# A change to a kernel

A Trainium2 kernel in raw Bass. Each change is traced through the code before it is run; then its result is given, and at the end why.

## The inputs

From the reference program:

~~~python
D_MODEL = 2048
BATCH = 1
SEQ = 256
DEPTH = 1
MIX_WIDTH = D_MODEL
POOL_WIDTH = MIX_WIDTH // 2
POOL_WINDOWS = (2, 4, 8, 16)
POOL_GROUP = POOL_WIDTH // len(POOL_WINDOWS)
ATTN_WIDTH = MIX_WIDTH - POOL_WIDTH
HEAD_DIM = 128
N_HEADS = ATTN_WIDTH // HEAD_DIM
DILATED_PATTERNS = ((128, 1), (512, 4), (2048, 16))
MAX_WINDOW = max(w for w, _ in DILATED_PATTERNS)
Q_BLOCK = 128
IN_WIDTH = POOL_WIDTH + 3 * ATTN_WIDTH
D_FF = 4 * D_MODEL
NORM_EPS = 1e-6
N_MEM = 256
D_MIX = D_MODEL
D_DELTA = D_MIX // 2
D_CONV = D_MIX - D_DELTA
DN_HEADS = 8
DN_HEAD_DIM = D_DELTA // DN_HEADS
DN_CONV_W = 4
DN_CHUNK = 64
CF_CONV_W = 31
XA_HEADS = 4
XA_HEAD_DIM = D_MODEL // XA_HEADS
D_FF_2 = 4 * D_MODEL
EPS = 1e-6
D_IN = 4 * D_DELTA + 2 * DN_HEADS + 2 * D_CONV
_drawn_inputs = setup_inputs
def setup_inputs(seed=0):
    out = dict(first_inputs(seed))
    for name, value in second_inputs(seed + 1).items():
        if name != "x":
            out[name + "_2"] = value
    return out
def setup_inputs(seed=0):
    import zlib
    import numpy as np
    out = dict(_drawn_inputs(seed))
    spreads = {}
    factors = {'norm_mix_g_2': 3.596,
     'dn_norm_g_2': 8.0,
     'cf_dw_b_2': 3.221,
     'cf_ln_g_2': 20.3,
     'cf_ln_b_2': 23.556,
     'norm_xa_g_2': 8.0,
     'norm_mem_g_2': 8.0,
     'norm_mlp_g_2': 12.62,
     'norm_final_g_2': 22.649}
    for name, (base, spread) in spreads.items():
        noise = np.random.default_rng([zlib.crc32(name.encode()), seed]).standard_normal(out[name].shape)
        drawn = base * np.exp(spread * noise) if base else spread * noise
        out[name] = __import__('jax').numpy.asarray(drawn.astype(out[name].dtype))
    for name, factor in factors.items():
        out[name] = (out[name] * factor).astype(out[name].dtype)
    return out
~~~

## The kernel

This version passes the check below. Parts that the changes do not touch are left out, as marked.

~~~python
from contextlib import ExitStack
import numpy as np
import concourse.bass as bass
from concourse import mybir
F32 = mybir.dt.float32
F32R = mybir.dt.float32r
ACT = mybir.ActivationFunctionType
ALU = mybir.AluOpType
AX_X = mybir.AxisListType.X
P = 128
T = 256
TT = T // P
D = 2048
KT = D // P
FF = 4 * D
HALF = FF // 2
HK = HALF // P
EPS = 1e-6
COLS = 1024
BANK = 512
STEP = 2
# ... lines 22 to 25 left out
HEADS = 8
HD = 128
CHUNK = 64
WINDOWS = (2, 4, 8, 16)
GROUP = 256
# ... lines 31 to 34 left out
XHD = D // XHEADS
# ... lines 36 to 47 left out
    own = i[:, None] // SIDE == i[None, :] // SIDE
# ... lines 49 to 70 left out
class Own:
    def __init__(self, eng, sem):
        self.eng, self.sem, self.n = eng, sem, 0
    def mark(self, ins):
        self.n += 1
        ins.then_inc(self.sem, 1)
    def wait(self):
        self.eng.wait_ge(self.sem, self.n)
def build(nc, x, mem, vectors, squares, alibi, pool_avg, w_in, pool_w, pool_scale, w_out, w_up, w_down,
          final_g, w_in2, a_log, dt_bias, w_out2, wq, wk, wv, wo, w1, w2, final_g2, out):
    ctx = ExitStack()
    with ctx:
        def sem(name):
            return ctx.enter_context(nc.semaphore(name))
# ... lines 85 to 87 left out
        def at(name, shape, where, dtype=F32):
            return nc.alloc_sbuf_tensor_at(name, shape, dtype, offset=base + int(where * KB))
        X = at("residual", [P, TT, D], 0)
        HHI = at("stationary_hi", [P, KT, T], 16, F32R)
        HLO = at("stationary_lo", [P, KT, T], 32, F32R)
# ... lines 93 to 95 left out
        SQ = at("squares", [P, 5, P], 112)
        VEC = at("vectors", [P, 4, P], 117.5)
# ... lines 98 to 104 left out
        A0 = 121.5
        IDENT, TRI, SAME, NEGMASK, ONES = (SQ[:, n, :] for n in range(5))
        NORMS = 10
        ss = small("ss", [P, TT * NORMS])
# ... lines 109 to 134 left out
        LAST = at("last_columns", [P, TT, COLS], A0 + 64)
        ZEROS = at("zeros", [P, T], A0 + 80)
        PROJ = at("proj", [P, 4, TT, COLS], A0 + 0)
        U_ROWS, Q_ROWS, K_ROWS, V_ROWS = (PROJ[:, n] for n in range(4))
        QT = at("q_t", [P, HEADS, T], A0 + 32)
        KTT = at("k_t", [P, HEADS, T], A0 + 40)
        POOLW = at("pool_w", [P, len(WINDOWS), 2, GROUP], A0 + 48)
        POOLA = at("pool_avg", [P, len(WINDOWS), TT, T], A0 + 56)
        DT = at("pooled_t", [P, HEADS, T], A0 + 64)
        NS = P + T
        S1 = at("scores", [P, 2, NS], A0 + 72)
# ... lines 146 to 152 stand in the diff
        def slot(n):
            return A0 + 8 * n
        def rows_at(name, n):
# ... lines 156 to 227 left out
        ps = ctx.enter_context(nc.psum_tensor("ps", [P, 8, BANK], F32))
# ... lines 229 to 232 left out
        tables_landed = sem("tables_landed")
# ... lines 234 to 259 left out
        vec_ready = sem("vec_ready")
        halves_ready = sem("halves_ready")
        sq_done = sem("sq_done")
        rstd_ready = sem("rstd_ready")
        turned = sem("turned")
        ht_hi = sem("ht_hi")
        ht_lo = sem("ht_lo")
# ... lines 267 to 274 left out
        pool_own = sem("pool_own")
        qt_ready = sem("qt_ready")
        kt_ready = sem("kt_ready")
# ... lines 278 to 284 stand in the diff
        probs_turned = sem("probs_turned")
        pt_ready = sem("pt_ready")
        attended = sem("attended")
        y_attn = sem("y_attn")
        y_ready = sem("y_ready")
# ... lines 290 to 374 left out
        xpt = sem("xpt")
        xnormed = sem("xnormed")
        xatt = sem("xatt")
# ... lines 378 to 384 stand in the diff
        S_KV, P_KV = S_IN2 + 6 * PS, P_IN2 + 6
        S_OUT2, P_OUT2 = S_KV + 4 * PS, P_KV + 4
        S_Q, P_Q = S_OUT2 + 2 * PS, P_OUT2 + 2
        S_O, P_O = S_Q + 2 * PS, P_Q + 2
        S_MLP2, P_MLP2 = S_O + 2 * PS, P_O + 2
        GROUPS = [0, 1] * ((P_IN2 + 4) // 2) + [0, 0] + [0, 0, 1, 0] + [1, 0] * 3 + [0, 1] * HALF_PASSES
# ... lines 391 to 396 left out
        (H_IN, H_OUT, H_MLP, H_IN2, H_MEM, H_OUT2, H_XQ, H_XO, H_MLP2) = range(9)
        M_ROUNDS = [("m", q) for q in range(16)]
        ROUNDS = (["aq", "ak", (H_MLP, 0), (H_MLP, 1)] + M_ROUNDS[:8] + [(H_IN2, 0), (H_IN2, 1), "cq", "ck", "bq", "cv", "bv", "mm0", "mm1", "gl", "xk0", "xk1",
                  (H_XQ, 0), (H_XQ, 1), (H_MLP2, 0), (H_MLP2, 1)] + M_ROUNDS[8:])
        ALL, FIRST, SECOND = (0, 1, 2, 3), (0, 1), (2, 3)
        BY_POOL = {(H_MLP, 1): SECOND, (H_IN2, 1): SECOND, (H_XQ, 1): SECOND, (H_MLP2, 1): SECOND, "cq": SECOND, "ck": SECOND, "cv": SECOND,
                   "bq": ALL, "bv": SECOND, "mm0": SECOND, "mm1": SECOND, "gl": SECOND, "xk0": ALL, "xk1": ALL}
        BLOCKS = {"aq": (RT, RS_U), "ak": (RT, RS_U), (H_IN2, 0): (RT_IN2, RS_IN2), (H_IN2, 1): (RT_IN2, RS_IN2), "bq": (RT_BQ, RS_BQ),
                  "bv": (RT_BV, RS_BV), "mm0": (RT_M, RS_M[0]), "mm1": (RT_M, RS_M[1]), "gl": (RT_7, RS_U), "xk0": (RT_XQ, RS_XQ), "xk1": (RT_7, RS_U), (H_XQ, 0): (RT_XQ, RS_XQ), (H_XQ, 1): (RT_XQ, RS_XQ)}
        RT_AFTER = {"mm1": "mm0", "ak": "aq", (H_MLP, 0): "ak", (H_MLP, 1): (H_MLP, 0), ("m", 0): (H_MLP, 1), (H_IN2, 1): (H_IN2, 0), "cq": ("m", 7),
                    "ck": "cq", "cv": "ck", "bv": "cv", "xk1": "gl", (H_XQ, 0): "xk0", (H_XQ, 1): (H_XQ, 0), (H_MLP2, 0): "bv", (H_MLP2, 1): (H_MLP2, 0),
                    ("m", 8): (H_MLP2, 1)}
        RS_AFTER = {"ak": "aq", (H_MLP, 1): (H_MLP, 0), ("m", 0): (H_MLP, 1), (H_IN2, 1): (H_IN2, 0), "cq": ("m", 7), "ck": "cq", "bq": "ck",
                    "cv": "bq", "xk1": "gl", (H_XQ, 0): "xk0", (H_XQ, 1): (H_XQ, 0), (H_MLP2, 0): "cv", (H_MLP2, 1): (H_MLP2, 0), ("m", 8): (H_MLP2, 1)}
# ... lines 411 to 417 stand in the diff
            return ROUNDS[:ROUNDS.index(name) + 1]
        def turns(name):
            return TT * sum(n not in M_ROUNDS for n in upto(name))
# ... lines 421 to 429 left out
        def wait_used(eng, name):
# ... lines 431 to 438 left out
            elif name in ("aq", "ak"):
                eng.wait_ge((qt_ready, kt_ready)[name == "ak"], 1)
# ... lines 441 to 444 left out
            else:
                h, half = name
                eng.wait_ge(ht_hi, KT * h + KT // 2 * (half + 1))
                eng.wait_ge(ht_lo, KT * h + KT // 2 * (half + 1))
# ... lines 449 to 472 left out
            tokens = [i for i in ALL if i not in BY_POOL.get(name, ())]
            move(eng, name, tokens, hidden_landed, moved(name)[0] - 64 * len(tokens))
        def move_by_pool(eng, name):
# ... lines 476 to 482 stand in the diff
        def gain(k):
            return VEC[:, k // P, k % P:k % P + 1]
        def rstd_of(n, t):
            return rstd[:, TT * n + t:TT * n + t + 1]
        def tap(j, c):
            return VEC[:, 1, j * QK_TILES + c:j * QK_TILES + c + 1]
        def dw_vec(n, c):
            k = CONV * QK_TILES + n * HEADS + c
            return VEC[:, 1, k:k + 1]
# ... lines 492 to 497 stand in the diff
            return ps[:, bank, 0:PAIRS * SIDE].rearrange("p (u c) -> p u c", c=SIDE)
        block = ctx.enter_context(nc.Block())
        @block.sync
        def _(sp):
# ... lines 502 to 507 left out
            def load_pass(s0, w, c0, first=0, behind=None, move=None):
# ... lines 509 to 512 left out
            def load_x(n, first, end):
                cols = slice(first * P, end * P)
                sp.dma_start(X[:, :, cols], x.rearrange("(t p) d -> p t d", p=P)[:, :, cols]).then_inc(x_landed[n], 16)
            def load_mlp(m, s0, p_m, h, up, down):
                rows = down.rearrange("(h s j p) n -> h s p j n", h=2, j=STEP, p=P)
                for half in range(2):
                    h0, p0, q0 = s0 + half * HALF_STEPS, p_m + half * HALF_PASSES, 8 * m + 4 * half
                    for p in range(4):
                        c0 = half * HALF + p * COLS
# ... lines 522 to 578 left out
            sp.dma_start(out[0:P, 0:COLS], X[:, 0, 0:COLS]).then_inc(out_landed, 16)
            sp.wait_ge(last_final, 3)
            sp.dma_start(out[P:T, COLS:COLS + BANK], LAST[:, 1, 0:BANK]).then_inc(out_landed, 16)
            for c in range(2):
                sp.wait_ge(early_final, 3 + c)
                sp.dma_start(out[P:T, c * BANK:(c + 1) * BANK], X[:, 1, c * BANK:(c + 1) * BANK]).then_inc(out_landed, 16)
            sp.wait_ge(out_landed, 16 * 6)
        @block.gpsimd
        def _(pool):
            own = Own(pool, pool_own)
            pool.memset(halves[:], -0.5).then_inc(halves_ready, 1)
            pool.wait_ge(hi_ready, NRAW)
# ... lines 591 to 596 stand in the diff
            def root(n, width, power=None, times=None):
                cols = slice(TT * n, TT * n + TT)
                power = halves[:, 0:TT] if power is None else power
                pool.wait_ge(sq_done, TT * (n + 1))
                own.mark(pool.tensor_scalar(ms[:, cols], ss[:, cols], 1.0 / width, EPS, ALU.mult, ALU.add))
                own.wait()
                pool.wait_ge(halves_ready, 2)
                last = pool.tensor_tensor(rstd[:, cols], ms[:, cols], power, ALU.pow)
                if times is not None:
                    own.mark(last)
                    own.wait()
# ... lines 608 to 616 stand in the diff
            move_by_pool(pool, (H_MLP, 1))
            root(N_MLP, D, minus_ones[:])
            pool.wait_ge(at_lo, TT * 8)
            pool.wait_ge(at_hi, TT * 8)
            pool.dma_start(GB[:], final_g.partition_broadcast(P)).then_inc(final_landed, 16)
            move_by_pool(pool, (H_IN2, 1))
# ... lines 623 to 627 left out
            pool.dma_start(out.rearrange("(t p) d -> p t d", p=P), X[:]).then_inc(parked, 16)
# ... lines 629 to 639 left out
            own.wait()
            for n in range(2):
                own.mark(pool.tensor_tensor(l2r[:, n, :], l2[:, n, :], halves[:, 0:U16], ALU.pow))
            own.wait()
# ... lines 644 to 647 left out
            pool.dma_start(DEC[:], scratch.partition_broadcast(P)).then_inc(gates_landed, 16)
# ... lines 649 to 651 left out
            pool.wait_ge(ht_hi, KT * (H_MEM + 1))
            pool.wait_ge(ht_lo, KT * (H_MEM + 1))
# ... lines 654 to 661 left out
            own.wait()
            pool.tensor_tensor(orst[:], osum[:], halves[:, 0:U16], ALU.pow).then_inc(orst_ready, 1)
            pool.wait_ge(c31_done, 1)
            pool.dma_start(X[:], out.rearrange("(t p) d -> p t d", p=P)).then_inc(x_back, 16)
# ... lines 666 to 675 left out
            pool.dma_start(GB[:], final_g2.partition_broadcast(P)).then_inc(final_landed, 16)
# ... lines 677 to 681 left out
            for t in range(TT):
                col = slice(TT * N_F2 + t, TT * N_F2 + t + 1)
                part = ss_part[:, t:t + 1]
                own.wait()
# ... lines 686 to 693 left out
        def _(pe):
# ... lines 695 to 702 left out
            def turn8(src, half, group):
                turn_tiles(src, KT // 2 * half, KT // 2 * (half + 1), group)
# ... lines 705 to 714 left out
            def step(s, hi, lo, k, p, first, last, between=None):
                if s >= NSPLIT:
                    pe.wait_ge(hi_ready, s + 1)
                    pe.wait_ge(lo_ready, s + 1)
                slot, low, group = s % NSPLIT, s % NRAW, GROUPS[p]
                before = [n for n in range(p) if GROUPS[n] == group]
                for t, o_free in enumerate((out0, out1)):
                    if t and between:
                        between()
                    if first and before:
                        pe.wait_ge(o_free, before[-1] + 1)
                    if s < NSPLIT:
                        mm = as_it_comes(s, t)
                        continue
                    for j in range(STEP):
                        xh = hi[:, k + j, t * P:(t + 1) * P]
                        xl = lo[:, k + j, t * P:(t + 1) * P]
                        for c in range(2):
                            o = ps[:, 4 * group + 2 * t + c, :]
                            pe.matmul(o, xh, WHI[:, slot, j, c * BANK:(c + 1) * BANK], start=first and j == 0, stop=False)
                            pe.matmul(o, xh, WLO[:, low, j, c * BANK:(c + 1) * BANK], start=False, stop=False)
                        for c in range(2):
                            o = ps[:, 4 * group + 2 * t + c, :]
                            mm = pe.matmul(o, xl, WHI[:, slot, j, c * BANK:(c + 1) * BANK], start=False, stop=last and j == STEP - 1)
                    if last and t == 0:
                        mm.then_inc(t0_done, 1)
                mm.then_inc(w_used, 1)
# ... lines 742 to 787 left out
            def gemm_pass(s0, p, during=None, h=None):
                for k in range(PS):
                    if during:
                        during(k, 0)
                    if h is not None and s0 + k >= NSPLIT:
                        stationary(h, STEP * (k + 1))
                    step(s0 + k, HHI, HLO, STEP * k, p, k == 0, k == PS - 1,
                         between=(lambda k=k: during(k, 1)) if during else None)
            def mlp(m, s_m, p_m, h):
                pe.wait_ge(ht_lo, KT * h + KT // 2)
                for half in range(2):
                    s0, p0, a0 = s_m + half * HALF_STEPS, p_m + half * HALF_PASSES, TT * (8 * m + 4 * half)
# ... lines 800 to 822 left out
            def during_wq_in(k, j):
# ... lines 824 to 826 left out
                elif (k, j) == (6, 0):
                    pe.wait_ge(ht_lo, KT * H_IN + KT)
                    vec_turn()
                elif (k, j) == (7, 1):
                    pe.wait_ge(vec_ready, 2)
                elif (k, j) == (2, 0):
                    pe.wait_ge(x_landed[0], 32)
                    pe.wait_ge(ht_lo, KT * H_IN + KT // 2)
# ... lines 835 to 869 left out
            def during_u(k, j):
# ... lines 871 to 882 left out
                if (k, j) == (PS - 1, 0):
                    pe.wait_ge(y_attn, HEADS)
                    pe.wait_ge(y_ready, 1)
                    turn8(lambda k, t: Q_ROWS[:, t, k * P:(k + 1) * P], 0, 0)
            gemm_pass(S_IN + PS, P_IN + 1)
            gemm_pass(S_IN + 2 * PS, P_IN + 2)
            pe.wait_ge(qt_ready, 1)
# ... lines 890 to 918 stand in the diff
                    for c in range(HEADS):
                        last = pe.transpose(ps[:, 4 * group + 2 * t + c // 4, (c % 4) * P:(c % 4 + 1) * P], src[:, c, t * P:(t + 1) * P], IDENT)
                last.then_inc(done, 1)
# ... lines 922 to 1120 left out
            def xattend(h, b0):
                pe.wait_ge(xpt, h + 1)
                for d in range(XDT):
                    c0 = (h % 2) * XHD + d * P
# ... lines 1125 to 1166 left out
        def _(act):
            own = Own(act, act_own)
            def split_next(s):
                s += 1
                if s >= S_END:
                    return
                act.wait_ge(raw_landed[s % NRAW], 16 * (s // NRAW + 1))
                if s >= NSPLIT:
                    act.wait_ge(w_used, s - NSPLIT + 1)
                act.activation(WHI[:, s % NSPLIT], RAW[:, s % NRAW], ACT.Copy).then_inc(hi_ready, 1)
# ... lines 1177 to 1179 left out
            def split_turned(h, g, half, group):
                split_tiles(h, g, KT // 2 * half, KT // 2 * (half + 1), group)
# ... lines 1182 to 1195 left out
            def left(s_end, p, t, dst, func=ACT.Copy, norm=None):
# ... lines 1197 to 1201 left out
                scale = 1.0
                if norm is not None:
                    act.wait_ge(rstd_ready, norm + 1)
                    scale = rstd_of(norm, t)
# ... lines 1206 to 1209 left out
            def mlp(m, s_m, p_m, norm, h, g_of):
                for half in range(2):
                    s0, p0, q0 = s_m + half * HALF_STEPS, p_m + half * HALF_PASSES, 8 * m + 4 * half
# ... lines 1213 to 1217 left out
                    for k in range(AHEAD, HALF_STEPS + AHEAD):
# ... lines 1219 to 1229 left out
                        elif m == 1 and half == 1 and k == HALF_STEPS - HK // STEP + 4:
                            for t, o in enumerate((out0, out1)):
                                act.wait_ge(o, p0 + 5)
                                act.activation(LAST[:, t, :], X[:, t, 0:COLS], ACT.Square,
                                               accum_out=ss[:, TT * N_F2 + t:TT * N_F2 + t + 1]).then_inc(last_sq, 1)
            def probs(h):
# ... lines 1236 to 1238 left out
                act.activation(S1[:, s, P:NS], S1[:, s, P:NS], ACT.Exp, bias=nmax[:, s, 1:2], accum_out=den[:, h, 1:2]).then_inc(probs_ready, 1)
            def turned_probs(h):
# ... lines 1241 to 1244 left out
                act.activation(PT1[:, s, :], ps[:, 2 + s, 0:NS], ACT.Copy).then_inc(pt_ready, 1)
            act.dma_start(X[:, :, 0:T], x.rearrange("(t p) d -> p t d", p=P)[:, :, 0:T]).then_inc(x_landed[0], 16)
            act.wait_ge(halves_ready, 1)
            act.activation(table_warm[:], halves[:, 0:1], ACT.Copy)
            act.wait_ge(vec_ready, 1)
            split_tiles(H_IN, lambda k: G_IN + k, 0, STEP, 1)
            act.wait_ge(first_landed, 16)
            act.activation(WHI[:, 0, 0], RAW[:, 0, 0], ACT.Copy).then_inc(first_hi, 1)
            act.wait_ge(raw_landed[0], 16)
            act.activation(WHI[:, 0, 1], RAW[:, 0, 1], ACT.Copy).then_inc(hi_ready, 1)
            split_tiles(H_IN, lambda k: G_IN + k, STEP, 2 * STEP, 1)
            for n in range(4):
                for k in range(PS):
# ... lines 1258 to 1268 left out
                    elif n in (1, 2) and k == 5:
                        wait_landed(act, ("aq", "ak")[n - 1])
                        act.activation((QT, KTT)[n - 1][:].rearrange("p h (j r) -> p h j r", r=SIDE),
                                       RS_U[:].rearrange("p t i m r -> p m (t i) r"), ACT.Copy).then_inc((qt_ready, kt_ready)[n - 1], 1)
# ... lines 1273 to 1278 left out
                    if (n, k) == (3, 6):
                        act.wait_ge(y_attn, HEADS)
                        for t in range(TT):
                            act.activation(QT[:, 4 * t:4 * t + 4, :].rearrange("p h t -> p (h t)"), Q_ROWS[:, t, :], ACT.Square,
                                           accum_out=ss[:, TT * N_ATT + t:TT * N_ATT + t + 1]).then_inc(sq_done, 1)
                    elif (n, k) == (3, 7):
                        split_turned(H_OUT, lambda k: G_OUT + k, 0, 0)
            ahead(S_OUT)
            left(S_IN + 4 * PS, P_IN + 3, 0, U_ROWS[:, 0, :], norm=N_IN)
            for n in range(2):
# ... lines 1289 to 1304 stand in the diff
            mlp(0, S_MLP, P_MLP, N_MLP, H_MLP, G_MLP)
            act.wait_ge(ba_landed, 16)
            act.activation(BAW[:, :, 0:NBA], BARAW[:], ACT.Copy).then_inc(ba_split, 1)
            flat_low = ps[:, 0:4, :].rearrange("p b n -> p (b n)")
            flat_high = ps[:, 4:8, :].rearrange("p b n -> p (b n)")
            def conv_load(n):
# ... lines 1311 to 1314 left out
                act.activation(CIN[:, :, CONV - 1:].rearrange("p c (j r) -> p c j r", r=SIDE), RS[:].rearrange("p t i m r -> p m (t i) r"), ACT.Copy).then_inc(cin_ready, 1)
# ... lines 1316 to 1318 left out
            def back_store(n, dst):
                wait_landed(act, ("bq", None, "bv")[n])
                act.activation(dst[:, 0, :].rearrange("p (h i c) -> p h i c", h=HEADS, c=SIDE),
                               (RS_BQ, None, RS_BV)[n][:, :, 0].rearrange("p i h c -> p h i c"), ACT.Copy).then_inc(sec0, 1)
            def conv_store(dst, group):
                act.wait_ge(conv_back, 1)
                act.activation(dst[:, 0, :], ps[:, 4 * group:4 * group + 2, :].rearrange("p b n -> p (b n)"), ACT.Copy).then_inc(sec0, 1)
            def square_heads(n, src):
# ... lines 1327 to 1330 left out
                act.activation(SQT[:].rearrange("p t h d -> p (t h d)"), src.rearrange("p t d -> p (t d)"), ACT.Square).then_inc(l2_sq, 1)
            for k in range(AHEAD, PS):
                split_next(S_IN2 + k)
                if k == 1:
                    act.wait_ge(out1, P_IN2)
# ... lines 1336 to 1341 left out
            for k in range(PS):
# ... lines 1343 to 1345 left out
                elif k == 1:
# ... lines 1347 to 1351 left out
                    act.activation(sp_e[:], sp_e[:], ACT.Exp, scale=-1.0).then_inc(spe_ready, 1)
                elif k == 3:
                    conv_load(0)
                elif k == 5:
                    act.wait_ge(gate_summed, 1)
                    act.activation(egl[:].rearrange("p (t b) h -> p b t h", b=2), ps[:, 0:2, 32:48].rearrange("p b (t h) -> p b t h", h=HEADS), ACT.Exp)
                    act.activation(gcs[:].rearrange("p t h -> p (t h)"), ps[:, 0, 0:U16], ACT.Copy).then_inc(gcs_ready, 1)
# ... lines 1359 to 1530 left out
            def xprobs_of(h, b0):
# ... lines 1532 to 1535 left out
                for q in range(TT):
                    last = act.activation(PX[:, s, q, :], ps[:, b0 + s, q * T:(q + 1) * T], ACT.Exp, bias=nmax[:, s, q:q + 1],
                                          scale=float(XHD) ** -0.5, accum_out=den[:, h, q:q + 1])
# ... lines 1539 to 1575 left out
            act.activation(QXT[:, 8:16, :].rearrange("p k t -> p (k t)"), flat_low, ACT.Copy).then_inc(kx_ready, 1)
# ... lines 1577 to 1593 left out
            def square_last(t, c):
                act.wait_ge(last_added, 2 * t + c + 1)
                act.activation(ps[:, 2 * t + c, :], X[:, t, COLS + c * BANK:COLS + (c + 1) * BANK], ACT.Square,
                               accum_out=ss_last[:, t, c:c + 1]).then_inc(last_sq, 1)
            def scale_early(t, c):
# ... lines 1599 to 1601 left out
                act.activation(v, v, ACT.Copy, scale=rstd_of(N_F2, t)).then_inc(early_final, 1)
# ... lines 1603 to 1613 left out
        def _(dve):
            own = Own(dve, dve_own)
            def split_next(s):
                s += 1
                if s >= S_END:
                    return
                dve.wait_ge(hi_ready, s + 1)
                dve.tensor_tensor(WLO[:, s % NRAW], RAW[:, s % NRAW], WHI[:, s % NSPLIT].bitcast(F32), ALU.subtract).then_inc(lo_ready, 1)
            def split_turned(h, g, half, group):
                split_tiles(h, g, KT // 2 * half, KT // 2 * (half + 1), group)
            def split_tiles(h, g, first, end, group):
                for k in range(first, end):
                    dve.wait_ge(ht_hi, KT * h + k // 2 * 2 + 2)
                    v = ps[:, 4 * group + (k % 8) // 2, (k % 2) * T:(k % 2 + 1) * T]
                    if g is None:
                        dve.tensor_tensor(HLO[:, k, :], v, HHI[:, k, :].bitcast(F32), ALU.subtract).then_inc(ht_lo, 1)
                    else:
                        dve.scalar_tensor_tensor(HLO[:, k, :], v, gain(g(k)), HHI[:, k, :].bitcast(F32), ALU.mult, ALU.subtract).then_inc(ht_lo, 1)
            def turn(name, rows, p):
                if name in RT_AFTER:
                    wait_landed(dve, RT_AFTER[name])
                for t, o in enumerate((out0, out1)):
                    dve.wait_ge(o, p + 1)
# ... lines 1637 to 1643 stand in the diff
                dve.wait_ge(silu_ready, n + 1)
                for t in range(TT):
                    dve.transpose(blocks_of(name)[0][:, :, t],
                                  COUT[:, :, t * P:(t + 1) * P].rearrange("p h (j r) -> p j h r", r=SIDE)).then_inc(blocks_turned, 1)
            def split_blocks(h, g0, half):
                for m in range(KT // 2):
                    k = KT // 2 * half + m
                    dve.wait_ge(ht_hi, KT * h + k // 2 * 2 + 2)
                    dve.scalar_tensor_tensor(HLO[:, k, :].rearrange("p (j r) -> p j r", r=SIDE),
                                             blocks_of((h, half))[1][:, :, :, m, :].rearrange("p t i r -> p (t i) r"), gain(g0 + k),
                                             HHI[:, k, :].bitcast(F32).rearrange("p (j r) -> p j r", r=SIDE),
                                             ALU.mult, ALU.subtract).then_inc(ht_lo, 1)
# ... lines 1656 to 1663 left out
            def add_residual(s_end, p, c0):
                for t, o in enumerate((out0, out1)):
                    if t == 0:
                        dve.wait_ge(t0_done, p + 1)
                    else:
                        dve.wait_ge(w_used, s_end)
                    g = 4 * GROUPS[p] + 2 * t
                    v = X[:, t, c0:c0 + COLS]
                    dve.tensor_tensor(v, ps[:, g:g + 2, :].rearrange("p b n -> p (b n)"), v, ALU.add).then_inc(o, 1)
# ... lines 1673 to 1675 left out
            def add_scaled(s_end, p, c0, norm):
                dve.wait_ge(rstd_ready, norm + 1)
                for t, o in enumerate((out0, out1)):
                    if t == 0:
                        dve.wait_ge(t0_done, p + 1)
                    else:
                        dve.wait_ge(w_used, s_end)
                    g = 4 * GROUPS[p] + 2 * t
                    v = X[:, t, c0:c0 + COLS]
                    dve.scalar_tensor_tensor(v, ps[:, g:g + 2, :].rearrange("p b n -> p (b n)"), rstd_of(norm, t), v, ALU.mult, ALU.add).then_inc(o, 1)
            def ahead_and_residual(s_next, p):
                split_next(s_next)
                add_residual(s_next, p, COLS)
            def mlp(m, s_m, p_m, norm, h, g_of):
                for half in range(2):
                    s0, p0, q0 = s_m + half * HALF_STEPS, p_m + half * HALF_PASSES, 8 * m + 4 * half
                    def turned_blocks(p):
                        g = 4 * GROUPS[p0 + p]
                        wait_landed(dve, RT_AFTER["m", q0 + p])
                        for t, o in enumerate((out0, out1)):
                            if t == 0:
                                dve.wait_ge(t0_done, p0 + p + 1)
                            else:
                                dve.wait_ge(w_used, s0 + (p + 1) * PS)
# ... lines 1700 to 1706 left out
                    def hidden_lo(p):
                        for t in range(TT):
                            dve.wait_ge(at_hi, TT * (q0 + p) + t + 1)
                            tiles = slice(8 * p, 8 * p + 8), slice(t * P, (t + 1) * P)
                            dve.tensor_tensor(ALO[:, tiles[0], tiles[1]].rearrange("p m (i r) -> p m i r", r=SIDE),
                                              RS[:, t].rearrange("p i m r -> p m i r"),
                                              AHI[:, tiles[0], tiles[1]].bitcast(F32).rearrange("p m (i r) -> p m i r", r=SIDE), ALU.subtract).then_inc(at_lo, 1)
                    for k in range(AHEAD, HALF_STEPS + AHEAD):
# ... lines 1715 to 1728 left out
                        elif m == 0 and half == 1 and k == HALF_STEPS - 7:
                            dve.wait_ge(w_used, s0 + HALF_STEPS - 8)
# ... lines 1731 to 1733 left out
                        elif m == 1 and half == 1 and k == HALF_STEPS - HK // STEP + 6:
                            dve.wait_ge(final_landed, 32)
                            dve.wait_ge(last_sq, TT)
                            for t in range(TT):
                                dve.tensor_tensor(X[:, t, 0:COLS], X[:, t, 0:COLS], GB[:, 0:COLS], ALU.mult).then_inc(gained, 1)
# ... lines 1739 to 1743 left out
            own.wait()
            dve.tensor_tensor(VEC[:, 0, G_IN2:G_IN2 + KT], VEC[:, 0, G_IN2:G_IN2 + KT], VEC[:, 0, G_F1:G_F1 + KT], ALU.mult).then_inc(vec_ready, 1)
            dve.wait_ge(vec_ready, 1)
            def biased(h):
                s = h % 2
                slope = 2.0 ** (-8.0 * (h + 1) / HEADS)
                own.wait()
                own.mark(dve.scalar_tensor_tensor(BIAS[:], ALIBI[:, 0, :], -slope, ALIBI[:, 1, :], ALU.mult, ALU.add))
                own.wait()
# ... lines 1753 to 1756 left out
                own.wait()
                own.mark(dve.tensor_reduce(nmax[:, s, 0:1], S1[:, s, 0:P], AX_X, ALU.max))
                own.mark(dve.tensor_reduce(nmax[:, s, 1:2], S1[:, s, P:NS], AX_X, ALU.max))
                own.wait()
                dve.tensor_scalar(nmax[:, s, :], nmax[:, s, :], -1.0, None, ALU.mult).then_inc(max_ready, 1)
            def weighted(h):
# ... lines 1763 to 1765 left out
                own.wait()
# ... lines 1767 to 1769 left out
            def normalised(n, rows):
                dve.wait_ge(rstd_ready, n + 1)
                for t in range(TT):
                    last = dve.tensor_scalar(rows[:, t, :], rows[:, t, :], rstd_of(n, t), None, ALU.mult)
                last.then_inc(y_ready, 1)
            split_tiles(H_IN, lambda k: G_IN + k, 0, STEP, 1)
            dve.wait_ge(first_hi, 1)
            dve.tensor_tensor(WLO[:, 0, 0], RAW[:, 0, 0], WHI[:, 0, 0].bitcast(F32), ALU.subtract).then_inc(first_lo, 1)
            dve.wait_ge(hi_ready, 1)
            dve.tensor_tensor(WLO[:, 0, 1], RAW[:, 0, 1], WHI[:, 0, 1].bitcast(F32), ALU.subtract).then_inc(lo_ready, 1)
            split_tiles(H_IN, lambda k: G_IN + k, STEP, 2 * STEP, 1)
            for n in range(4):
                for k in range(PS):
                    split_next(S_IN + n * PS + k)
                    if (n, k) == (0, 0):
                        split_tiles(H_IN, lambda k: G_IN + k, 2 * STEP, 8, 1)
                    elif (n, k) == (0, 2):
                        split_turned(H_IN, lambda k: G_IN + k, 1, 1)
                    elif (n, k) == (0, 5):
                        dve.wait_ge(vec_turned, 2)
                        dve.tensor_copy(VEC[:, 1:, :].rearrange("p n c -> p (n c)"), ps[:, 7, P:BANK]).then_inc(vec_ready, 1)
                    elif n > 0 and k == 0:
                        left(S_IN + n * PS, P_IN + n - 1, PROJ[:, IN_COLS[n - 1], 1, :], N_IN)
# ... lines 1793 to 1799 stand in the diff
                        for h in range(2 * k - 4, 2 * k - 2):
                            weighted(h)
                    if (n, k) == (3, 6):
                        normalised(N_ATT, Q_ROWS)
                    elif (n, k) == (3, 7):
                        split_turned(H_OUT, lambda k: G_OUT + k, 0, 0)
            ahead(S_OUT)
            left(S_IN + 4 * PS, P_IN + 3, U_ROWS[:, 1, :], N_IN)
            for n in range(2):
# ... lines 1809 to 1830 stand in the diff
                for t in range(TT):
                    dve.wait_ge(rstd_ready, n + 1)
                    dve.scalar_tensor_tensor(dst[:, t, :], X[:, t, :], rstd_of(n, t), GB[:], ALU.mult, ALU.mult).then_inc(x_final, 1)
            dve.wait_ge(ba_split, 1)
            dve.tensor_tensor(BAW[:, :, NBA:], BARAW[:], BAW[:, :, 0:NBA].bitcast(F32), ALU.subtract).then_inc(ba_split, 1)
            low = ps[:, 0:4, :].rearrange("p b n -> p (b n)")
            high = ps[:, 4:8, :].rearrange("p b n -> p (b n)")
            def conv4_tap(n, j):
# ... lines 1839 to 1844 left out
                for c in range(HEADS):
# ... lines 1846 to 1848 left out
                    else:
                        if c == 0:
                            own.wait()
# ... lines 1852 to 1882 left out
            def sum_squares(n):
                dve.wait_ge(l2_sq, n + 1)
                dve.tensor_reduce(l2[:, n, :], SQT[:].rearrange("p t h d -> p (t h) d"), AX_X, ALU.add).then_inc(l2_sum, 1)
            def softplus_gate():
                dve.wait_ge(spe_ready, 1)
                own.mark(dve.tensor_scalar(sp_z[:], sp_e[:], 2.0, None, ALU.add))
                own.wait()
                own.mark(dve.reciprocal(sp_z[:], sp_z[:]))
                own.wait()
                own.mark(dve.tensor_tensor(sp_z[:], sp_z[:], sp_e[:], ALU.mult))
                own.wait()
                own.mark(dve.tensor_tensor(sp_q[:], sp_z[:], sp_z[:], ALU.mult))
                own.wait()
                own.mark(dve.tensor_scalar(sp_p[:], sp_q[:], 1.0 / (2 * LOG_TERMS - 1), None, ALU.mult))
                for n in range(LOG_TERMS - 2, 0, -1):
                    own.wait()
# ... lines 1899 to 2291 left out
~~~

## The check

Each version is built for the chip and then run in the instruction-level simulator with its race detector on. The run must end, and the outputs must be finite and agree with the reference within bounds. A version can fail by a data race, a semaphore race, a deadlock, NaN or inf, wrong values, a read of memory that it has not written, or a refusal by the build. The simulator fills memory that was never written with NaN and refuses most reads of bytes that still belong to an earlier tile.

## Change 1, to the kernel above

~~~diff
--- before.py
+++ after.py
@@ -146,7 +146,9 @@
         PT1 = at("probs_t", [P, 2, NS], A0 + 76)
         ALIBI = at("alibi", [P, 2, NS], A0 + 80)
         BIAS = at("bias", [P, NS], A0 + 83)
-        PSB = at("pool_scale", [P, COLS], A0 + 16)
+        PSQ = at("pooled_squares", [P, HEADS, T], A0 + 0)
+        pool_col = at("pool_scale_columns", [P, HEADS], 114.5)
+        pool_gain = at("pool_scale_and_gain", [P, HEADS], 114.5 + 0.125)
         nmax = small("nmax", [P, 2, 2])
         den = small("den", [P, HEADS, 2])
         rden = small("rden", [P, 2, 2])
@@ -278,7 +280,7 @@
         pooled = sem("pooled")
         pooled_ready = sem("pooled_ready")
         pool_out = sem("pool_out")
-        y_pool = sem("y_pool")
+        pool_tree = sem("pool_tree")
         scored = sem("scored")
         max_ready = sem("max_ready")
         probs_ready = sem("probs_ready")
@@ -378,7 +380,7 @@
         PS = D // (STEP * P)
         S_IN, P_IN = 0, 0
         S_OUT, P_OUT = S_IN + 4 * PS, P_IN + 4
-        S_MLP, P_MLP = S_OUT + 2 * PS, P_OUT + 2
+        S_MLP, P_MLP = S_OUT + 2 * PS, P_OUT + 4
         HALF_STEPS = 4 * PS + 2 * (HK // STEP)
         HALF_PASSES = 6
         S_IN2, P_IN2 = S_MLP + 2 * HALF_STEPS, P_MLP + 2 * HALF_PASSES
@@ -411,7 +413,7 @@
         for q in range(16):
             if q % 8:
                 RT_AFTER["m", q] = RS_AFTER["m", q] = ("m", q - 1)
-        X_PASS = {H_MLP: P_OUT, H_IN2: P_IN2 - 2, H_XQ: P_OUT2, H_MLP2: P_O}
+        X_PASS = {H_MLP: (P_OUT + 1, P_OUT + 3), H_IN2: (P_IN2 - 2, P_IN2 - 1), H_XQ: (P_OUT2, P_OUT2 + 1), H_MLP2: (P_O, P_O + 1)}
         def blocks_of(name):
             return BLOCKS.get(name, (RT, RS))
         def upto(name):
@@ -476,7 +478,7 @@
             tokens = BY_POOL[name]
             move(eng, name, tokens, second_landed, moved(name)[1] - 64 * len(tokens))
         MEMORY_TILES = [range(0)] * 3 + [range(4), range(4, 6), range(6, 8), range(8, 10), range(10, 12), range(12, 14), range(14, 16)]
-        TURNED = {H_IN: 0, H_OUT: 8, H_OUT2: 16}
+        TURNED = {H_IN: 0, H_OUT: 8, H_OUT2: 12}
         (N_IN, N_ATT, N_POOL, N_MLP, N_F1, N_IN2, N_MEM, N_XQ, N_MLP2, N_F2) = range(NORMS)
         G_IN, G_OUT, G_MLP, G_IN2, G_XQ, G_MEM, G_MLP2, G_F1 = 0, 16, 32, 48, 64, 80, 96, 112
         G_DN = P + CONV * QK_TILES + 3 * HEADS
@@ -492,6 +494,8 @@
         def dw_tap(j, c):
             k = j * HEADS + c
             return VEC[:, 2 + k // 124, k % 124:k % 124 + 1]
+        def pooled_tile(m):
+            return ps[:, 4 + m // 2, (m % 2) * T:(m % 2 + 1) * T]
         def blocks(w):
             return w.rearrange("(s j p) n -> s p j n", j=STEP, p=P)
         def of_level(bank):
@@ -591,6 +595,7 @@
             pool.dma_start(ALIBI[:], alibi).then_inc(tables_landed, 16)
             pool.dma_start(POOLW[:], pool_w.rearrange("g (c p) f -> p g c f", p=P)).then_inc(tables_landed, 16)
             pool.dma_start(POOLA[:], pool_avg).then_inc(tables_landed, 16)
+            pool.dma_start(pool_col[:], pool_scale.rearrange("(m p) -> p m", p=P), allow_slow_non_contiguous=True).then_inc(tables_landed, 16)
             pool.dma_start(alog[:], a_log.partition_broadcast(P)).then_inc(gates_landed, 16)
             pool.dma_start(dtb[:], dt_bias.partition_broadcast(P)).then_inc(gates_landed, 16)
             pool.memset(minus_ones[:], -1.0).then_inc(halves_ready, 1)
@@ -608,9 +613,6 @@
                     last = pool.tensor_tensor(rstd[:, cols], rstd[:, cols], rstd[:, TT * times:TT * times + TT], ALU.mult)
                 last.then_inc(rstd_ready, 1)
             root(N_IN, D)
-            pool.wait_ge(kt_ready, 1)
-            pool.wait_ge(tables_landed, 48)
-            pool.dma_start(PSB[:], pool_scale.partition_broadcast(P)).then_inc(tables_landed, 16)
             root(N_ATT, COLS)
             root(N_POOL, COLS)
             pool.dma_start(BARAW[:], w_in2[:, 4 * COLS:4 * COLS + NBA].rearrange("(k p) n -> p k n", p=P)).then_inc(ba_landed, 16)
@@ -890,29 +892,40 @@
             pe.wait_ge(kt_ready, 1)
             gemm_pass(S_IN + 3 * PS, P_IN + 3, during_u)
             def during_out_a(k, j):
-                if (k, j) == (1, 0):
+                if (k, j) == (0, 1):
                     left(P_IN + 3)
-                    pe.wait_ge(tables_landed, 48)
+                    pe.wait_ge(tables_landed, 64)
                     for n in range(2 * len(WINDOWS)):
-                        for t in range(TT):
-                            last = pe.matmul(ps[:, 4 + n // 2, (n % 2) * T + t * P:(n % 2 + 1) * T], U_ROWS[:, t, n * P:(n + 1) * P],
-                                             POOLA[:, n // 2, t, t * P:], start=t == 0, stop=t == TT - 1)
+                        for t, (c0, c1) in enumerate(((0, P + WINDOWS[n // 2]), (P, T))):
+                            last = pe.matmul(ps[:, 4 + n // 2, (n % 2) * T + c0:(n % 2) * T + c1], U_ROWS[:, t, n * P:(n + 1) * P],
+                                             POOLA[:, n // 2, t, c0:c1], start=t == 0, stop=t == TT - 1, skip_group_check=True)
                     last.then_inc(pooled, 1)
-                elif (k, j) == (2, 0):
+                elif (k, j) == (1, 0):
                     pe.wait_ge(pooled_ready, 1)
-                    pe.wait_ge(tables_landed, 48)
+                    for g in range(len(WINDOWS)):
+                        for f in range(2):
+                            for c in range(2):
+                                last = pe.matmul(ps[:, 4 + g, f * T:(f + 1) * T], POOLW[:, g, c, f * P:(f + 1) * P], DT[:, 2 * g + c, :],
+                                                 start=c == 0, stop=c == 1)
+                        last.then_inc(pool_out, 1)
+                elif (k, j) == (2, 1):
+                    pe.wait_ge(pool_tree, 1)
+                    pe.wait_ge(ht_lo, KT * H_OUT + KT)
                     for t in range(TT):
-                        for g in range(len(WINDOWS)):
-                            for c in range(2):
-                                last = pe.matmul(ps[:, 4 + 2 * t + g // 2, (g % 2) * GROUP:(g % 2 + 1) * GROUP],
-                                                 DT[:, 2 * g + c, t * P:(t + 1) * P], POOLW[:, g, c, :], start=c == 0, stop=c == 1)
+                        last = pe.matmul(ps[:, 4, t:t + 1], PSQ[:, 0, t * P:(t + 1) * P], ONES[:, 0:1], start=True, stop=True)
                     last.then_inc(pool_out, 1)
-                elif (k, j) == (4, 0):
-                    pe.wait_ge(y_ready, 2)
-                    turn8(lambda k, t: U_ROWS[:, t, (k - HEADS) * P:(k - HEADS + 1) * P], 1, 1)
+            def half_pass(s0, p, k0, during=None):
+                for k in range(PS // 2):
+                    if during:
+                        during(k, 0)
+                    step(s0 + k, HHI, HLO, STEP * (k0 + k), p, k == 0, k == PS // 2 - 1,
+                         between=(lambda k=k: during(k, 1)) if during else None)
             pe.wait_ge(ht_lo, KT * H_OUT + KT // 2)
-            gemm_pass(S_OUT, P_OUT, during_out_a, H_OUT)
-            gemm_pass(S_OUT + PS, P_OUT + 1)
+            half_pass(S_OUT, P_OUT, 0, during_out_a)
+            pe.wait_ge(sq_done, TT * (N_POOL + 1))
+            half_pass(S_OUT + PS // 2, P_OUT + 1, PS // 2)
+            half_pass(S_OUT + PS, P_OUT + 2, 0)
+            half_pass(S_OUT + PS + PS // 2, P_OUT + 3, PS // 2)
             mlp(0, S_MLP, P_MLP, H_MLP)
             def turn_back(src, group, done):
                 for t in range(TT):
@@ -1289,16 +1302,17 @@
                 for k in range(PS):
                     if n > 0 or k >= AHEAD:
                         split_next(S_OUT + n * PS + k)
-                    if (n, k) == (0, 2):
+                    if (n, k) == (0, 1):
                         act.wait_ge(pooled, 1)
                         act.activation(DT[:].rearrange("p h t -> p (h t)"), ps[:, 4:8, :].rearrange("p b n -> p (b n)"), ACT.Copy).then_inc(pooled_ready, 1)
-                    elif (n, k) == (0, 3):
-                        act.wait_ge(y_pool, 1)
-                        for t in range(TT):
-                            act.activation(DT[:, 4 * t:4 * t + 4, :].rearrange("p h t -> p (h t)"), U_ROWS[:, t, :], ACT.Square,
-                                           accum_out=ss[:, TT * N_POOL + t:TT * N_POOL + t + 1]).then_inc(sq_done, 1)
-                    elif (n, k) == (0, 4):
-                        split_turned(H_OUT, lambda k: G_OUT + k, 1, 1)
+                    elif (n, k) == (0, 2):
+                        act.wait_ge(vec_ready, 3)
+                        for m in range(HEADS):
+                            act.wait_ge(pool_out, m // 2 + 1)
+                            act.activation(HHI[:, HEADS + m, :], pooled_tile(m), ACT.Copy, scale=pool_gain[:, m:m + 1]).then_inc(ht_hi, 1)
+                        for m in range(HEADS):
+                            last = act.activation(PSQ[:, m, :], pooled_tile(m), ACT.Square, scale=pool_col[:, m:m + 1])
+                        last.then_inc(pooled_ready, 1)
                     elif (n, k) == (1, 6):
                         split_blocks(H_MLP, G_MLP, 0)
             ahead(S_MLP)
@@ -1637,7 +1651,7 @@
                     dve.transpose(blocks_of(name)[0][:, t, :].rearrange("p (g m r) -> p g m r", g=P // SIDE, r=SIDE),
                                   rows[:, t, :].rearrange("p (m g r) -> p g m r", g=P // SIDE, r=SIDE)).then_inc(blocks_turned, 1)
             def turn_residual(h, half):
-                turn((h, half), X[:, :, COLS * half:COLS * (half + 1)], X_PASS[h] + half)
+                turn((h, half), X[:, :, COLS * half:COLS * (half + 1)], X_PASS[h][half])
             def turn_conv(name, n):
                 if name in RT_AFTER:
                     wait_landed(dve, RT_AFTER[name])
@@ -1793,7 +1807,7 @@
                     elif n in (1, 2) and k == 1:
                         turn(("aq", "ak")[n - 1], (Q_ROWS, K_ROWS)[n - 1], P_IN + n - 1)
                     if n == 3 and 1 <= k < 1 + HEADS // 2:
-                        dve.wait_ge(tables_landed, 48)
+                        dve.wait_ge(tables_landed, 64)
                         for h in range(2 * k - 2, 2 * k):
                             biased(h)
                     if n == 3 and 2 <= k < 2 + HEADS // 2:
@@ -1809,22 +1823,37 @@
                 for k in range(PS):
                     if n > 0 or k >= AHEAD:
                         split_next(S_OUT + n * PS + k)
-                    if (n, k) == (0, 3):
-                        dve.wait_ge(pool_out, 1)
+                    if (n, k) == (0, 1):
                         dve.wait_ge(tables_landed, 64)
-                        for t in range(TT):
-                            last = dve.tensor_tensor(U_ROWS[:, t, :], ps[:, 4 + 2 * t:6 + 2 * t, :].rearrange("p b n -> p (b n)"), PSB[:], ALU.mult)
-                        last.then_inc(y_pool, 1)
-                        normalised(N_POOL, U_ROWS)
+                        dve.tensor_tensor(pool_gain[:], pool_col[:], VEC[:, 0, G_OUT + HEADS:G_OUT + KT], ALU.mult).then_inc(vec_ready, 1)
+                    elif (n, k) == (0, 2):
+                        dve.wait_ge(vec_ready, 3)
+                        for m in range(HEADS):
+                            dve.wait_ge(ht_hi, KT * H_OUT + HEADS + m + 1)
+                            dve.scalar_tensor_tensor(HLO[:, HEADS + m, :], pooled_tile(m), pool_gain[:, m:m + 1],
+                                                     HHI[:, HEADS + m, :].bitcast(F32), ALU.mult, ALU.subtract).then_inc(ht_lo, 1)
+                    elif (n, k) == (0, 3):
+                        dve.wait_ge(pooled_ready, 2)
+                        for m in (4, 2, 1):
+                            last = dve.tensor_tensor(PSQ[:, 0:m, :], PSQ[:, 0:m, :], PSQ[:, m:2 * m, :], ALU.add)
+                            if m > 1:
+                                own.mark(last)
+                                own.wait()
+                        last.then_inc(pool_tree, 1)
+                        dve.wait_ge(pool_out, len(WINDOWS) + 1)
+                        dve.tensor_copy(ss[:, TT * N_POOL:TT * N_POOL + TT], ps[:, 4, 0:TT]).then_inc(sq_done, TT)
                     elif (n, k) == (0, 4):
-                        split_turned(H_OUT, lambda k: G_OUT + k, 1, 1)
+                        add_residual(S_OUT + PS // 2, P_OUT, 0)
                     elif (n, k) == (1, 0):
-                        add_residual(S_OUT + PS, P_OUT, 0)
+                        add_scaled(S_OUT + PS, P_OUT + 1, 0, N_POOL)
+                    elif (n, k) == (1, 4):
+                        add_residual(S_OUT + PS + PS // 2, P_OUT + 2, COLS)
                     elif (n, k) == (1, 1):
                         turn_residual(H_MLP, 0)
                     elif (n, k) == (1, 6):
                         split_blocks(H_MLP, G_MLP, 0)
-            ahead_and_residual(S_MLP, P_OUT + 1)
+            split_next(S_MLP)
+            add_scaled(S_MLP, P_OUT + 3, COLS, N_POOL)
             mlp(0, S_MLP, P_MLP, N_MLP, H_MLP, G_MLP)
             def final(n, dst):
                 dve.wait_ge(final_landed, 16)
~~~

### Trace

1. Hunks in order.
 - Buffers: PSB is dropped. PSQ (8 KiB at A0+0, over U_ROWS) and pool_col and pool_gain (32 bytes each at 114.5 and 114.625) are added.
 - Semaphores: y_pool is replaced by pool_tree.
 - Passes: P_MLP becomes P_OUT + 4, X_PASS holds pairs, and TURNED[H_OUT2] goes from 16 to 12.
 - pooled_tile(m) names bank 4 + m//2.
 - Pool queue: pool_col is loaded as the fourth table, and the PSB load goes with its waits.
 - PE: narrower pooling matmuls, transposed pool projection, a ones matmul into bank 4, four half passes.
 - ACT: eight scaled copies to HHI and eight squares to PSQ.
 - DVE: pool_gain, eight HLO splits, a tree, ss, add_residual and add_scaled.

2. Layout. SQ is 5·128·4 = 2560 bytes, so it ends at 114.5, and VEC starts at 117.5. The two 32-byte arrays fit between them. What else lies there is left out. If it is the buffer of a later load such as BARAW, that load follows root(N_POOL), hence sq_done 6. DVE reaches sq_done only after `dve.wait_ge(pool_out, len(WINDOWS) + 1)`, which PE signals after `pe.wait_ge(ht_lo, KT * H_OUT + KT)`. Readers of both arrays are finished by then.

3. Passes. P_OUT = 4, so the half passes are 4, 5, 6, 7 and P_MLP = 8, P_IN2 = 20. GROUPS starts with [0, 1]·12, giving groups 0, 1, 0, 1; parity after them is kept. Pass 4 waits for out ≥ 3, pass 5 for out ≥ 4. DVE frees 4 at (0,4), 5 at (1,0), 6 at (1,4), 7 at the end. turn_residual(H_MLP, 0) uses pass 5 and half 1 uses pass 7, the last additions to each column half. Counts agree.

4. Pooling matmul. Is the part beyond P + w left unset by the narrow first matmul? With w = 2, t = 0 writes columns 0..129 with start and t = 1 writes 128..255 without. The Trainium skill's PSUM page says start clears the bits of the whole bank; then columns 128..129 add and 130..255 overwrite. Token block 0 reaches at most column 127 + w − 1. For odd n, the start clears bits of the finished even tile only, without touching its data. Correct.

5. Projection. Bank 4+g, half f receives POOLW[:, g, c, f·P:].T times DT[:, 2g+c, :], so pooled_tile(2g+f) holds channels (2g+f)·128 onward, transposed. `"(m p) -> p m"` gives pool_col the same order. HHI tile 8+m matches gain G_OUT+8+m. The root scale moves behind the product through `add_scaled(..., N_POOL)` on passes 5 and 7, whose stationary tiles are 8..15. Algebra holds.

6. Tables. ALIBI, POOLW, POOLA and pool_col make 64, and the printed waits ask 64. ACT reads pool_col after vec_ready 3, which DVE raises after its wait for 64. Ordered.

7. PSQ over U_ROWS. ACT writes PSQ after pool_out 4; PE issued that after pooled_ready, which followed `pooled`, the last read of U_ROWS. DVE's write of U_ROWS[:, 1] precedes through left(P_IN + 3). Closed.

8. Deadlock at PE (2,1)? It needs pool_tree from DVE (0,3), behind split_next(S_OUT + 3), which prepares S_OUT + 4. ACT then needs w_used ≥ S_OUT + 5 − NSPLIT, while PE has reached S_OUT + 2. The wait is met if NSPLIT ≥ 3 and would cycle if it is 2. NSPLIT is left out. PE (1,0) waits for ACT (0,1), which needs w_used ≥ S_OUT + 3 − NSPLIT against S_OUT + 1: met at 2 already. No verdict can rest on the first.

9. Bank 4 reuse. The ones matmul writes ps[:, 4, 0:2]. ACT's squares ended (pooled_ready 2, tree, pool_tree), and DVE's splits ended (ht_lo wait). DVE's copy to ss raises sq_done by 2, reaching 6, and `pe.wait_ge(sq_done, TT * (N_POOL + 1))` stands before pass 5 writes banks 4..7. Closed. The increment of 2 on a compute instruction departs from the usual 1; no printed line shows the builder refusing it.

10. Concurrent readers of banks 4..7. ACT at (0,2) runs
 `act.activation(HHI[:, HEADS + m, :], pooled_tile(m), ...).then_inc(ht_hi, 1)` for m = 0..7. DVE runs `dve.wait_ge(ht_hi, KT * H_OUT + HEADS + m + 1)` and then reads pooled_tile(m). Does anything keep them off one bank?
 - m = 0: ACT finishes tile 0 and ht_hi becomes 25. DVE is released and reads bank 4, columns 0..255. ACT, with pool_out ≥ 1 already met for m = 1, goes on to bank 4, columns 256..511. Both cover all 128 partitions, and no semaphore stands between them.
 - m = 2: ACT's tile 3 and DVE's tile 2 share bank 5 in the same way; m = 6 does it in bank 7.

11. How the neighbouring code treats that pair. split_tiles has the same tile layout, `ps[:, 4 * group + (k % 8) // 2, ...]`, but waits `KT * h + k // 2 * 2 + 2`: for k = 8 it waits for both tiles of the bank. Each tile has its own gain, so the rounding up serves to let ACT leave the bank first. The new wait drops it. left() likewise has ACT on t = 0 and DVE on t = 1, two banks apart.

12. Is a read against a read harmless? The PSUM page says that two different engines on one bank and quadrant collide, ScalarE read with VectorE read included, even on disjoint columns. Disjoint columns do not close the suspicion.

13. The squares add a second unordered pair: after tile 7 ACT returns to bank 4 with `act.activation(PSQ[:, m, :], pooled_tile(m), ACT.Square, ...)` without waiting for ht_lo, while DVE may still be on later tiles. ACT passes on to banks 6 and 7 with no wait on DVE's reads.

14. Remaining places. w_used for add_residual at (0,4) is S_OUT + 4, the end of pass 4. TURNED drops by 4 since only tiles 0..7 of H_OUT are turned by PE, two per bank. DT's old use as square scratch is gone.

15. Weighing. The algebra, written bits, overlay and pass counts hold. The unseen NSPLIT leaves a hang possible. The clearest fault is step 10: DVE is released on tile 2i exactly while ACT takes tile 2i+1 of the same bank, on every ordinary schedule and before PE (2,1) is reached. A detector that counts PSUM bank conflicts would report it first. The doubt left is whether two reads are counted.

Verdict before the run: it fails with a data race (chance of passing: 36 in 100).

### Result

The version failed with a data race.

~~~text
PsumBankConflict: PSUM bank conflict (core 0): DVE READ(ps) and the earlier Activation READ(ps) both use PSUM bank 4, partitions 0-31, and nothing orders them: the earlier instruction is Activation instruction #100 and engine DVE is only synchronized with Activation instructions through #99.
Prior Instruction I-14686 : ACT Activation wait:S[pool_out]>=1 out=[dt.float32r@stationary_hi_50_set+2304:[[4096, 128], [1, 256]]] in=[dt.float32@ps_set+2304:[[4096, 128], [1, 256]], 0, dt.float32@pool_scale_and_gain_100_set+1:[[8, 128], [1, 1]], 0] func=ActivationFunctionType.Copy  update:S[ht_hi]++1
Current Instruction I-16684 : DVE TensorScalarPtr wait:S[ht_hi]>=25 out=[dt.float32r@stationary_lo_51_set+2048:[[4096, 128], [1, 256]]] in=[dt.float32@ps_set+2048:[[4096, 128], [1, 256]], dt.float32@pool_scale_and_gain_100_set:[[8, 128], [1, 1]], dt.float32@stationary_hi_50_set+2048:[[4096, 128], [1, 256]]] op0=AluOpType.mult reverse0=False op1=AluOpType.subtract reverse1=False apply_transpose=False is_tensor_scalar_addr=False is_scalar_tensor_tensor=True is_tensor_tensor_scan=False negate_second_output=False  update:S[ht_lo]++1
~~~

## Trying a fix

Step 10: Activation #100 reads tile 1 (ps+2304), DVE tile 0 (ps+2048), both bank 4; `S[ht_hi]>=25` covers only #99. Step 13's squares need bank-wise `ht_lo` waits. Step 8's cycle cannot be ruled out while NSPLIT is left out, so (2, 1) moves to (3, 1).

~~~diff
--- before.py
+++ after.py
@@ -909,5 +909,5 @@
                                                  start=c == 0, stop=c == 1)
                         last.then_inc(pool_out, 1)
-                elif (k, j) == (2, 1):
+                elif (k, j) == (3, 1):
                     pe.wait_ge(pool_tree, 1)
                     pe.wait_ge(ht_lo, KT * H_OUT + KT)
@@ -1312,4 +1312,5 @@
                             act.activation(HHI[:, HEADS + m, :], pooled_tile(m), ACT.Copy, scale=pool_gain[:, m:m + 1]).then_inc(ht_hi, 1)
                         for m in range(HEADS):
+                            act.wait_ge(ht_lo, KT * H_OUT + HEADS + m // 2 * 2 + 2)
                             last = act.activation(PSQ[:, m, :], pooled_tile(m), ACT.Square, scale=pool_col[:, m:m + 1])
                         last.then_inc(pooled_ready, 1)
@@ -1830,5 +1831,5 @@
                         dve.wait_ge(vec_ready, 3)
                         for m in range(HEADS):
-                            dve.wait_ge(ht_hi, KT * H_OUT + HEADS + m + 1)
+                            dve.wait_ge(ht_hi, KT * H_OUT + HEADS + m // 2 * 2 + 2)
                             dve.scalar_tensor_tensor(HLO[:, HEADS + m, :], pooled_tile(m), pool_gain[:, m:m + 1],
                                                      HHI[:, HEADS + m, :].bitcast(F32), ALU.mult, ALU.subtract).then_inc(ht_lo, 1)
~~~

DVE enters each bank after both scaled copies, and ACT returns after both DVE reads. ACT issues all eight copies before waiting on `ht_lo`, so no cycle arises. At (3, 1) `w_used` can reach S_OUT + 3, which lets DVE reach its tree even with two split slots. Left-out users of 114.5, other `vec_ready` counts and the `sq_done` increment of 2 remain risks, but the visible counts agree. Chance of passing: 77 in 100.

The patched version passed the check.

The pass confirms that bank-wise waits in both directions satisfy the check; this version was not run on a chip. They cure the conflict and give up DVE's start between two ACT copies of a bank. The move to (3, 1) is another matter: the definition of NSPLIT is left out and no run showed a hang at (2, 1), so it may only delay the ones matmul.

## Why change 1 failed

The deciding rule is on the Trainium skill's PSUM page: two engines on one bank and quadrant collide, ScalarE read with VectorE read included, even at disjoint columns. Before the change, `k // 2 * 2 + 2` in the split held DVE until ACT had left the bank.

A chip would be harmed when the reads overlap: by that page the execute ends with status 1004 and colliding readers mostly get wrong data. This kernel on a chip is not run.

The trace in hindsight. Step 10 decided it, and step 11 found what protects the older code.

The result settles step 15's doubt, since two reads are counted as a conflict. Step 13's second pair, the squares returning to the banks, was not named by the message; in the patched version ACT waits on `ht_lo` before them. Step 8 rested on NSPLIT, which is left out. The patched version moves that wait to (3, 1) and ends, which does not show whether (2, 1) would have hung. Step 9's increment of `TT` is kept there and is accepted.

To carry over. When PSUM is handed from one engine to another tile by tile and two tiles share a bank and a quadrant, check that the wait covers every access of the first engine to that bank and quadrant that could overlap the second engine's, reads included, not just the tile handed over. Check the way back too, if the first engine returns to the bank.
